# A change to a kernel

A Trainium2 kernel in Tile. Each change is traced through the code before it is run; then its result is given, and at the end why.

## The inputs

From the reference program:

~~~python
D_MODEL = 1024
BATCH = 1
SEQ = 512
DEPTH = 2
DEC_BATCH = 1
DEC_SEQ = 64
PAST_LEN = 512
CHUNK = 64
Q_BLOCK = 128
SB_HEADS = 4
SB_HD = 64
SB_W = SB_HEADS * SB_HD
GLA_HEADS = 4
GLA_DK = 32
GLA_DV = 64
GLA_QK_W = GLA_HEADS * GLA_DK
GLA_W = GLA_HEADS * GLA_DV
GLA_GATE_RANK = 16
GLA_TAU = 16.0
GLA_BLOCK = 16
MLA_HEADS = 8
MLA_Q_LORA = 256
MLA_KV_LORA = 128
MLA_NOPE = 64
MLA_ROPE = 32
MLA_V = 64
MLA_W = MLA_HEADS * MLA_V
ROPE_THETA = 10000.0
MIX_W = SB_W + GLA_W + MLA_W
N_IN = 3 * SB_W + 2 * GLA_QK_W + 2 * GLA_W + GLA_GATE_RANK + MLA_Q_LORA + MLA_KV_LORA + MLA_ROPE
MEM_LEN = 256
MEM_HEADS = 4
MEM_HD = 128
MEM_W = MEM_HEADS * MEM_HD
D_FF = -(-8 * D_MODEL // (3 * 256)) * 256
NORM_EPS = 1e-6
kernel_name = 'hybrid_sb_gla_mla_stream_step'
~~~

The reference program's inputs, by name, type and shape:

~~~text
x_prompt: float32 [1, 512, 1024]
x_sample: float32 [1, 64, 1024]
mem_prompt: float32 [1, 256, 1024]
cache_sb_k: float32 [2, 1, 512, 4, 64]
cache_sb_v: float32 [2, 1, 512, 4, 64]
state_gla: float32 [2, 1, 4, 32, 64]
cache_mla_latent: float32 [2, 1, 512, 128]
cache_mla_krope: float32 [2, 1, 512, 32]
cache_mem_k: float32 [2, 1, 256, 4, 128]
cache_mem_v: float32 [2, 1, 256, 4, 128]
g_mix_norm: float32 [2, 1024]
w_in: float32 [2, 1024, 1968]
w_gla_gate: float32 [2, 16, 128]
b_gla_gate: float32 [2, 128]
g_gla_out: float32 [2, 64]
g_sb_out: float32 [2, 64]
g_cq: float32 [2, 256]
w_uq: float32 [2, 256, 768]
g_qn: float32 [2, 64]
g_qr: float32 [2, 32]
g_kr: float32 [2, 32]
g_ckv: float32 [2, 128]
w_ukv: float32 [2, 128, 1024]
g_kn: float32 [2, 64]
g_mla_out: float32 [2, 64]
w_out: float32 [2, 1024, 1024]
g_cross_norm: float32 [2, 1024]
g_mem_norm: float32 [2, 1024]
w_cq: float32 [2, 1024, 512]
w_ck: float32 [2, 1024, 512]
w_cv: float32 [2, 1024, 512]
g_cqn: float32 [2, 128]
g_ckn: float32 [2, 128]
w_co: float32 [2, 512, 1024]
g_ffn_norm: float32 [2, 1024]
w_gate: float32 [2, 1024, 2816]
w_up: float32 [2, 1024, 2816]
w_down: float32 [2, 2816, 1024]
~~~

## The kernel

This version passes the check below. Parts that the changes do not touch are left out, as marked.

~~~python
from contextlib import ExitStack
import numpy as np
import concourse.bass as bass
import concourse.tile as tile
from concourse import mybir
from concourse.masks import make_identity
from concourse._compat import with_exitstack
F32 = mybir.dt.float32
F32R = mybir.dt.float32r
U32 = mybir.dt.uint32
AF = mybir.ActivationFunctionType
ALU = mybir.AluOpType
AX = mybir.AxisListType
DEPTH = 2
D = 1024
NP = 512
NS = 64
T = NP + NS
PAST = 512
HF = T // 2
KD = D // 128
D_FF = 2816
MEM = 256
EPS = 1e-6
TILES = [(0, 128), (128, 128), (256, 128), (384, 128), (512, 64)]
BIGN = 2304
MLA_SCALE = 96 ** -0.5
MEM_SCALE = 128 ** -0.5
GLA_SCALE = 32 ** -0.5
FFN_GROUPS = [(0, 3), (3, 3), (6, 3), (9, 2)]
@with_exitstack
def tile_hybrid(ctx, tc, ins, outs):
    nc = tc.nc
    I = ins
    (y_p, y_s, o_kp, o_vp, o_sp, o_latp, o_krp, o_mk, o_mv, o_ks, o_vs, o_ss, o_lats, o_krs) = outs
    const = ctx.enter_context(tc.tile_pool(name="const", bufs=1))
    wp = ctx.enter_context(tc.tile_pool(name="wp", bufs=2))
    bp = ctx.enter_context(tc.tile_pool(name="bp", bufs=12))
    up = ctx.enter_context(tc.tile_pool(name="up", bufs=3))
    sp = ctx.enter_context(tc.tile_pool(name="sp", bufs=8))
    pp = ctx.enter_context(tc.tile_pool(name="pp", bufs=1, space=bass.MemoryType.PSUM))
    uid = [0]
    phase = ["in"]
    UB = {"u": 3, "j": 2, "kp": 2, "sg": 2, "R": 1, "oS": 2}
    WB = {"wH": 3, "wL": 3}
    PB = {"D": 3, "S": 2, "T": 2, "O": 1}
    def nm(s):
        uid[0] += 1
        return f"{phase[0]}.{s}_{uid[0]}"
    def big(dt=F32, name="b"):
        return bp.tile([128, BIGN], dt, tag="big", name=nm(name))
    def big4(dt=F32, name="b"):
        return big(dt, name).rearrange("p (a t) -> p a t", t=T)
    def u(tag="u", name=None):
        return up.tile([128, T], F32, tag=tag, name=nm(name or tag), bufs=UB[tag])
    def pt4(name="pt"):
        return up.tile([128, 1024], F32, tag="pt", name=nm(name), bufs=2)
    def small(n, tag="s"):
        return sp.tile([128, 8], F32, tag=tag, name=nm(tag), bufs=8 if tag == "s" else 1)[:, :n]
    def small4():
        return sp.tile([128, 128], F32, tag="s4", name=nm("s4"), bufs=2)
    def ps_(tag):
        return pp.tile([128, 512], F32, tag=tag, name=nm(tag), bufs=PB[tag])
    def cst(shape, name, dt=F32):
        return const.tile(shape, dt, tag=name, name=name)
    TABLES = {AF.Ln: "natural_log_exp_and_others", AF.Exp: "natural_log_exp_and_others",
              AF.Sigmoid: "sigmoid_and_others", AF.Silu: "silu_and_others"}
    held = {"set": None, "load": None, "users": []}
    def behind(ins, earlier):
        tc.add_manual_dep(ins, earlier.name,
                          mybir.DependencyInfo(mybir.DependencyClass.NoSync, mybir.DependencyReason.DATA),
                          reason="one table set at a time")
    def act(out, in_, func, **kw):
        name = TABLES.get(func)
        if name is not None and name != held["set"]:
            load = nc.scalar.preload_act_table_set(name).ins
            for i in held["users"]:
                behind(load, i)
            held.update(set=name, load=load, users=[load])
        ins = nc.scalar.activation(out, in_, func, **kw).ins
        if name is not None:
            behind(ins, held["load"])
            held["users"].append(ins)
    def copyA(out, in_, scale=None):
        if scale is None:
            act(out, in_, AF.Copy)
        else:
            act(out, in_, AF.Identity, scale=scale)
    def tt(out, a, b, op, eng=None):
        (eng or nc.vector).tensor_tensor(out, a, b, op=op)
    def stt(out, a, s, b, op0, op1):
        nc.vector.scalar_tensor_tensor(out, a, s, b, op0=op0, op1=op1)
    MUL, ADD, SUB = ALU.mult, ALU.add, ALU.subtract
    X = const.tile([128, KD, T], F32, tag="X", name="X")
# ... lines 95 to 103 left out
    bd64 = cst([128, 128], "bd64")
# ... lines 105 to 109 left out
    eps1 = cst([128, 1], "eps1")
# ... lines 111 to 125 left out
    rC = cst([128, 5, 16], "rC")
    rS = cst([128, 5, 32], "rS")
    for tab, src in ((rC, I["rope_cos"][:, 0:16]), (rS, I["rope_sin"])):
        nc.sync.dma_start(tab[:, 0:4, :], src[0:512].rearrange("(t p) c -> p t c", p=128))
        nc.sync.dma_start(tab[0:64, 4, :], src[512:576])
    grow = u("u", "grow")[0:84, 0:128]
    nc.vector.memset(grow, 1.0)
    for r0, g in ((0, "g_mix_norm"), (16, "g_cross_norm"), (32, "g_ffn_norm"), (48, "g_mem_norm")):
# ... lines 134 to 137 left out
    for r0, g in ((72, "g_sb_out"), (74, "g_gla_out"), (76, "g_mla_out")):
# ... lines 139 to 141 left out
    nc.sync.dma_start(grow[80:82, 0:64], I["g_kn"])
    gT = cst([128, 84], "gT")
    ps = ps_("T")
    nc.tensor.transpose(ps[:, 0:84], grow, ident[0:84, 0:84])
    nc.vector.tensor_copy(gT, ps[:, 0:84])
    nc.vector.tensor_tensor(gT[:, 78:80], gT[:, 78:80], gT[:, 80:82], op=ALU.mult)
    def layer_gains(l):
        g = up.tile([128, 192], F32, tag="gb", name=nm("gb"), bufs=1)
        c = 0
        for name, n in (("g_ckv", 128), ("g_kr", 32), ("g_qr", 32)):
            nc.sync.dma_start(g[:, c:c + n], I[name][l:l + 1, :].broadcast_to([128, n]))
            c += n
        return g
    def rstd_small(ss, inv_n):
        nc.vector.tensor_scalar(ss, ss, inv_n, EPS, op0=MUL, op1=ADD)
        rows, n = ss.shape[0], ss.shape[1]
        nc.gpsimd.tensor_tensor(ss, ss, mhalf[0:rows, 0:n], op=ALU.pow)
    def rstd_act(ss, inv_n):
        act(ss, ss, AF.Ln, scale=inv_n, bias=eps1[0:ss.shape[0]])
        act(ss, ss, AF.Exp, scale=-0.5)
    def load_w(src, kt, n, src2=None, by="m"):
        n1 = n
        if src2 is not None:
            n += src2.shape[1]
        raw = wp.tile([128, 2048], F32, tag="wraw", name=nm("wraw"), bufs=2)[:, :kt * n].rearrange("p (k n) -> p k n", n=n)
        nc.sync.dma_start(raw[:, :, 0:n1], src.rearrange("(k p) n -> p k n", p=128))
        if src2 is not None:
            nc.sync.dma_start(raw[:, :, n1:n], src2.rearrange("(k p) n -> p k n", p=128))
        parts = []
        if by == "m":
            pc = min(n, 1024 // kt // 128 * 128)
            cuts = [(slice(0, kt), slice(c, min(c + pc, n))) for c in range(0, n, pc)]
        else:
            pk = min(kt, 1024 // n)
            cuts = [(slice(k, min(k + pk, kt)), slice(0, n)) for k in range(0, kt, pk)]
        for ks, cs in cuts:
            nk, ncol = ks.stop - ks.start, cs.stop - cs.start
            H, L = (wp.tile([128, 1024], F32R, tag=tag, name=nm(tag), bufs=WB[tag])[:, 0:nk * ncol].rearrange(
                "p (k n) -> p k n", n=ncol) for tag in ("wH", "wL"))
            copyA(H, raw[:, ks, cs])
            tt(L, raw[:, ks, cs], H, SUB)
            parts.append((H, L))
        if by == "m":
            return [lambda k, c0, c1, i=i: parts[c0 // pc][i][:, k, c0 % pc:c0 % pc + c1 - c0] for i in range(2)]
        return [lambda k, c0, c1, i=i: parts[k // pk][i][:, k % pk, c0:c1] for i in range(2)]
    def mm(out, l, r, first=True, last=True):
        nc.tensor.matmul(out, lhsT=l, rhs=r, start=first, stop=last)
    def mm3(out, lH, lL, rH, rL, first, last):
        mm(out, lH, rH, first, False)
        mm(out, lH, rL, False, False)
        mm(out, lL, rH, False, last)
    def tr(out, in_):
        n = in_.shape[0]
        nc.tensor.transpose(out, in_, ident[0:n, 0:n])
    def ws(w, m0, kt, aH, aL, evac):
        wH, wL = w
        for a in range(2):
            cs = slice(a * HF, (a + 1) * HF)
            d = ps_("D")[:, 0:HF]
            for k in range(kt):
                mm3(d, wH(k, m0, m0 + 128), wL(k, m0, m0 + 128), aH(k)[:, cs], aL(k)[:, cs], k == 0, k == kt - 1)
            evac(a, cs, d)
    def split_to(src, H, L):
        copyA(H, src)
        tt(L, src, H, SUB)
    def rstd_bcast(acc, ones, r, scale=1.0):
        for a in range(2):
            cs = slice(a * HF, (a + 1) * HF)
            d = ps_("T")[:, 0:HF]
            mm(d, ones, acc[:, cs])
            act(r[:, cs], d, AF.Ln, scale=scale, bias=eps1)
        act(r, r, AF.Exp, scale=-0.5)
    class XNorm:
        def __init__(self, g0):
            self.g0 = g0
            self.H = [big4(F32R, "hH"), big4(F32R, "hH")]
            self.L = [big4(F32R, "hL"), big4(F32R, "hL")]
            self.acc = None
        def add(self, k):
            g = gT[:, self.g0 + k:self.g0 + k + 1]
            copyA(self.h(k), X[:, k, :], scale=g)
            stt(self.l(k), X[:, k, :], g, self.h(k), MUL, SUB)
            s = u()
            act(s, X[:, k, :], AF.Square)
            if k == 0:
                self.acc = s
            else:
                tt(s, s, self.acc, ADD, nc.gpsimd)
                self.acc = s
            if k == KD - 1:
                self.R = u("R")
                rstd_bcast(self.acc, ones_x, self.R)
        def h(self, k):
            return self.H[k // 4][:, k % 4, :]
        def l(self, k):
            return self.L[k // 4][:, k % 4, :]
    def o_norm(o, ones, gcol, dest=None, extra=None, scale=1.0):
        s = u()
        act(s, o, AF.Square)
        r = u()
        rstd_bcast(s, ones, r, scale)
        if dest is None:
            dest = r
        stt(dest, o, gT[:, gcol:gcol + 1], r, MUL, MUL)
        if extra is not None:
            tt(dest, dest, extra, MUL)
        return dest
    def x_add(k):
        def evac(a, cs, d):
            tt(X[:, k, cs], X[:, k, cs], d, ADD)
        return evac
# ... lines 253 to 262 left out
    def memory_kv(l, out):
        phase[0] = f"mem{l}"
        H = big(F32R, "mH")[:, 0:KD * MEM].rearrange("p (k c) -> p k c", c=MEM)
        L = big(F32R, "mL")[:, 0:KD * MEM].rearrange("p (k c) -> p k c", c=MEM)
# ... lines 267 to 285 left out
        kv = big(name="mkv")
# ... lines 287 to 323 left out
    def layer(l, xn):
        wi = I["w_in"][l]
        gbl = layer_gains(l)
        phase[0] = f"win{l}"
        Rn = small(5, "Rn")
        pt = ps_("T")
        for t, (r0, rn) in enumerate(TILES):
# ... lines 331 to 354 left out
            def ev(a, cs, d):
                tt(qp[0:64, 2 * p, cs], d[0:64], xn.R[0:64, cs], MUL)
                tt(qp[64:128, 2 * p + 1, cs], d[64:128], xn.R[64:128, cs], MUL)
            ws(w, p * 128, KD, xn.h, xn.l, ev)
        def ka1(t, r0, rn, ps):
            kn = u("j")[0:rn, 0:256]
            copyA(kn, ps, scale=Rn[0:rn, t:t + 1])
            dst = o_kp[l, 0, r0:r0 + rn] if t < 4 else o_ks[l, 0]
            nc.sync.dma_start(dst.rearrange("p h d -> p (h d)"), kn)
            return kn
        def ka2(t, r0, rn, kn):
            pt = ps_("T")
            for p in range(2):
                tr(pt[:, p * 128:p * 128 + rn], kn[:, p * 128:(p + 1) * 128])
            nc.vector.tensor_copy(sbk[:, :, r0:r0 + rn], pt[:, 0:256].rearrange("p (a c) -> p a c", c=128)[:, :, 0:rn])
        nat(256, 256, ka1, ka2)
        def va1(t, r0, rn, ps):
            copyA(sbv[0:rn, t, :], ps, scale=Rn[0:rn, t:t + 1])
            dst = o_vp[l, 0, r0:r0 + rn] if t < 4 else o_vs[l, 0]
            nc.sync.dma_start(dst.rearrange("p h d -> p (h d)"), sbv[0:rn, t, :])
# ... lines 375 to 384 left out
        st = {}
        def rest():
            phase[0] = f"win{l}"
            G = st["G"] = big4(name="G")
# ... lines 389 to 395 left out
            def vg1(t, r0, rn, ps):
                copyA(vg[0:rn, t, :], ps, scale=Rn[0:rn, t:t + 1])
# ... lines 398 to 402 left out
            krn = st["krn"] = up.tile([128, 288], F32, tag="krn", name=nm("krn"), bufs=1).rearrange("p (t c) -> p t c", c=32)
            def lat_T(src, rn, c0):
                pt = ps_("D")
                tr(pt[:, 0:rn], src)
                copyA(lat[:, 0, c0:c0 + rn], pt[:, 0:rn])
                tt(lat[:, 1, c0:c0 + rn], pt[:, 0:rn], lat[:, 0, c0:c0 + rn], SUB)
# ... lines 409 to 435 left out
                def ev(a, cs, d):
                    tt(G[:, 2 + p, cs], d, xn.R[:, cs], MUL)
                    s = u()[:, 0:HF]
                    act(s, G[:, 2 + p, cs], AF.Sigmoid)
                    tt(G[:, 2 + p, cs], G[:, 2 + p, cs], s, MUL, nc.gpsimd)
# ... lines 441 to 466 left out
        oSB = []
        def sb():
            for p in range(2):
                oS = u("oS")
                oSB.append(oS)
                for i in range(4):
                    phase[0] = f"sb{l}"
                    n = 128 * (i + 1)
                    PT = pt4("PT").rearrange("p (h c) -> p h c", h=2)
                    for hh in range(2):
                        h = 2 * p + hh
                        ps = ps_("S")[:, 0:n]
                        mm(ps, qp[:, h, i * 128:(i + 1) * 128], sbk[:, p, 0:n])
                        kp = u("kp")[:, 0:n]
                        sg = u("sg")[:, 0:n]
                        act(kp, ps, AF.Sigmoid, scale=-0.125)
                        act(sg, ps, AF.Sigmoid, scale=0.125)
                        for tl, fill in ((kp, 1.0), (sg, 0.0)):
                            nc.gpsimd.affine_select(tl[:, n - 128:n], tl[:, n - 128:n], pattern=[[-1, 128]],
                                                    compare_op=ALU.is_gt, fill=fill, base=0, channel_multiplier=1)
                        nc.vector.tensor_tensor_scan(kp[:, ::-1], kp[:, ::-1], zero1.broadcast_to([128, n]), 1.0,
                                                     op0=MUL, op1=ADD)
                        tt(sg[:, 0:n - 1], sg[:, 0:n - 1], kp[:, 1:n], MUL)
                        pt = ps_("T")[:, 0:n]
                        for j in range(i + 1):
                            tr(pt[:, j * 128:(j + 1) * 128], sg[:, j * 128:(j + 1) * 128])
                        if hh:
                            copyA(PT[:, hh, 0:n], pt)
                        else:
                            nc.vector.tensor_copy(PT[:, hh, 0:n], pt)
                    po = ps_("O")[:, 0:128]
                    for j in range(i + 1):
                        for hh in range(2):
                            h = 2 * p + hh
                            mm(po[hh * 64:hh * 64 + 64, :], sbv[:, j, h * 64:h * 64 + 64],
                               PT[:, hh, j * 128:(j + 1) * 128], j == 0, j == i)
                    copyA(oS[:, i * 128:(i + 1) * 128], po)
                    yield
                phase[0] = f"sb{l}"
                psp = ps_("S")
                psn = ps_("S")[:, 0:64]
                for hh in range(2):
                    q = qp[:, 2 * p + hh, 512:576]
                    mm(psp[hh * 64:hh * 64 + 64, :], q, sbk[:, p, T:T + 512])
                    mm(psn[hh * 64:hh * 64 + 64, :], q, sbk[:, p, 512:576])
                kp = u("kp")
                sg = u("sg")
                for tl, sc in ((kp, -0.125), (sg, 0.125)):
                    act(tl[:, 0:512], psp, AF.Sigmoid, scale=sc)
                    act(tl[:, 512:576], psn, AF.Sigmoid, scale=sc)
                for tl, fill in ((kp, 1.0), (sg, 0.0)):
                    for hh in range(2):
                        nc.gpsimd.affine_select(tl[hh * 64:hh * 64 + 64, 512:576], tl[hh * 64:hh * 64 + 64, 512:576],
                                                pattern=[[-1, 64]], compare_op=ALU.is_gt, fill=fill, base=0,
                                                channel_multiplier=1)
                nc.vector.tensor_tensor_scan(kp[:, ::-1], kp[:, ::-1], zero1.broadcast_to([128, T]), 1.0, op0=MUL, op1=ADD)
                tt(sg[:, 0:T - 1], sg[:, 0:T - 1], kp[:, 1:T], MUL)
                sample_pv(sg, lambda j, h: sbv[:, 5 + j, h * 64:h * 64 + 64],
                          lambda h: sbv[0:64, 4, h * 64:h * 64 + 64], p, oS)
                yield
        def sample_pv(pr, vpast, vnew, p, oS, r0=0):
            PT = pt4("PT")
            pt = ps_("T")
            for j in range(4):
                tr(pt[:, j * 128:(j + 1) * 128], pr[:, j * 128:(j + 1) * 128])
            nc.vector.tensor_copy(PT[:, 0:512], pt)
            pt = ps_("T")
            tr(pt[0:64, 0:128], pr[:, 512:576])
            copyA(PT[r0:r0 + 64, 512:640], pt[0:64, 0:128])
            po = ps_("O")[:, 0:64]
            for j in range(5):
                for hh in range(2):
                    h = 2 * p + hh
                    c = j * 128 + hh * 64
                    if j < 4:
                        mm(po[hh * 64:hh * 64 + 64, :], vpast(j, h), PT[:, c:c + 64], j == 0, False)
                    else:
                        mm(po[hh * 64:hh * 64 + 64, :], vnew(h), PT[r0:r0 + 64, c:c + 64], False, True)
            copyA(oS[:, 512:576], po)
        weave(sb(), 2, rest(), 1)
        mixH, mixL = [big4(F32R, "mixH")], [big4(F32R, "mixL")]
        def mix_put(i, v):
            split_to(v, mixH[i // 4][:, i % 4, :], mixL[i // 4][:, i % 4, :])
        G, vgx, vg, vga, lat, krn, cT = (st[x] for x in ("G", "vgx", "vg", "vga", "lat", "krn", "cT"))
        def gla():
            phase[0] = f"gla{l}"
            wg = small4()[0:16]
            agT = u("j", "agT")[0:16]
            Dp = vgx[:, 1360:1624].rearrange("p (d n) -> p d n", n=33)
            Ds = vgx[:, 1624:1944].rearrange("p (d n) -> p d n", n=5)
            Usf = vgx[:, 1944:2264]
            Us = Usf.rearrange("p (d n) -> p d n", n=5)
            s0 = small4()[:, 0:64]
            la, ed, eb, enb = u("kp", "la"), u("sg", "ed"), u("sg", "eb"), u("j", "enb")
            nc.sync.dma_start(wg, I["w_gla_gate"][l])
            nc.sync.dma_start(s0, I["state_gla"][l, 0].rearrange("h k v -> (h k) v"))
            pt = ps_("T")
            for t, (r0, rn) in enumerate(TILES[:4]):
                tr(pt[0:16, r0:r0 + rn], vga[0:rn, t, :])
            copyA(agT[:, 0:512], pt[0:16, :])
            pt = ps_("T")
            tr(pt[0:16, 0:64], vga[0:64, 4, :])
            copyA(agT[:, 512:576], pt[0:16, 0:64])
            bias = gT[:, 68 + l:69 + l]
            for a in range(2):
                cs = slice(a * HF, (a + 1) * HF)
                d = ps_("T")[:, 0:HF]
                mm(d, wg, agT[:, cs])
                act(la[:, cs], d, AF.Abs, bias=bias)
                nc.vector.tensor_scalar(ed[:, cs], d, bias, 0.0, op0=ADD, op1=ALU.min)
            act(la, la, AF.Exp, scale=-1.0)
            act(la, la, AF.Ln, bias=one1)
            tt(ed, ed, la, SUB)
            b = la
            scanm = u("kp", "scanm")
            nc.gpsimd.memset(scanm, 1.0)
            nc.gpsimd.memset(scanm.rearrange("p (n c) -> p n c", c=16)[:, :, 0:1], 0.0)
            nc.vector.tensor_tensor_scan(b, scanm, ed, 0.0, op0=MUL, op1=ADD)
# ... lines 585 to 603 left out
            U = Uf.rearrange("p (d n) -> p d n", n=33)
# ... lines 605 to 628 left out
            for c in range(8):
                sl = Uf[:, c * 264:(c + 1) * 264]
                nc.vector.tensor_tensor_scan(sl, Dp.rearrange("p d n -> p (d n)"), sl, 0.0, op0=MUL, op1=ADD)
            nc.vector.tensor_tensor_scan(Usf, Ds.rearrange("p d n -> p (d n)"), Usf, 0.0, op0=MUL, op1=ADD)
            sf = small4()
            nc.gpsimd.tensor_copy(sf[:, 0:64], U[:, :, 32])
            nc.gpsimd.tensor_copy(sf[:, 64:128], Us[:, :, 4])
            nc.sync.dma_start(o_sp[l, 0].rearrange("h k v -> (h k) v"), sf[:, 0:64])
            nc.sync.dma_start(o_ss[l, 0].rearrange("h k v -> (h k) v"), sf[:, 64:128])
            oG = [u("oS", "oG"), u("oS", "oG")]
            for t, (r0, rn) in enumerate(TILES):
                phase[0] = f"gla{l}"
                nb = rn // 16
                ps = ps_("S").rearrange("p (h c) -> p h c", c=128)
                mm(ps[0:rn, :, 0:rn], kt[:, r0:r0 + rn], qtx[:, :, r0:r0 + rn])
                at = u()[:, 0:512].rearrange("p (h c) -> p h c", c=128)
                nc.gpsimd.memset(at[0:rn, :, 0:rn], 0.0)
                nc.vector.copy_predicated(at[0:rn, :, 0:rn], trilm[0:rn, 0:rn].unsqueeze(1).broadcast_to([rn, 4, rn]),
                                          ps[0:rn, :, 0:rn])
                po = ps_("O").rearrange("p (h c) -> p h c", c=128)
                for h in range(4):
                    mm(po[0:64, h, 0:rn], vg[0:rn, t, h * 64:h * 64 + 64], at[0:rn, h, 0:rn], h == 0, False)
                for n in range(nb):
                    S = U[:, :, 8 * t + n] if t < 4 else Us[:, :, n]
                    mm(po[0:64, :, 16 * n:16 * n + 16], S, qtx[:, :, r0 + 16 * n:r0 + 16 * n + 16], False, n == nb - 1)
                for p in range(2):
                    copyA(oG[p][0:64, r0:r0 + rn], po[0:64, 2 * p, 0:rn])
                    nc.vector.tensor_copy(oG[p][64:128, r0:r0 + rn], po[0:64, 2 * p + 1, 0:rn])
                yield
            phase[0] = f"gla{l}"
            for p in range(2):
                mix_put(2 + p, o_norm(oG[p], bd64, 74 + l, extra=G[:, 2 + p, :]))
            yield
        qT = [big4(name="qT"), big4(name="qT")]
        def mlaq():
            w = load_w(I["w_uq"][l], 2, 768, by="k")
            late = None
            for t, (r0, rn) in enumerate(TILES):
                for a in range(2):
                    phase[0] = f"mlaq{l}"
                    d = ps_("D")[0:rn, 0:384]
                    for k in range(2):
                        mm3(d, cT[:, k, r0:r0 + rn], cT[:, 2 + k, r0:r0 + rn],
                            w[0](k, a * 384, (a + 1) * 384), w[1](k, a * 384, (a + 1) * 384), k == 0, k == 1)
                    s = small(8)[0:rn]
                    sq = u("j")[0:rn, 0:384]
                    act(sq, d, AF.Square)
                    s3 = sq.rearrange("p (h c) -> p h c", c=96)
                    nc.vector.tensor_reduce(s[:, 0:4], s3[:, :, 0:64], axis=AX.X, op=ADD)
                    nc.vector.tensor_reduce(s[:, 4:8], s3[:, :, 64:96], axis=AX.X, op=ADD)
                    nc.vector.tensor_scalar(s[:, 0:4], s[:, 0:4], 0.5, None, op0=MUL)
                    rstd_act(s, 1.0 / 32)
                    d3 = d.rearrange("p (h c) -> p h c", c=96)
                    q3 = s3
                    qf = q3[:, :, 64:96]
                    tt(qf, d3[:, :, 64:96], s[:, 4:8].unsqueeze(2).broadcast_to([rn, 4, 32]), MUL)
                    tt(qf, qf, gbl[0:rn, 160:192].unsqueeze(1).broadcast_to([rn, 4, 32]), MUL)
                    tt(q3[:, :, 0:64], d3[:, :, 0:64], s[:, 0:4].unsqueeze(2).broadcast_to([rn, 4, 64]), MUL)
                    qs = small4()[0:rn].rearrange("p (h c) -> p h c", c=32)
                    for b in range(2):
                        tt(qs[:, :, b * 16:b * 16 + 16], qf[:, :, (1 - b) * 16:(1 - b) * 16 + 16],
                           rS[0:rn, t, b * 16:b * 16 + 16].unsqueeze(1).broadcast_to([rn, 4, 16]), MUL, nc.gpsimd)
                    for b in range(2):
                        qh = qf[:, :, b * 16:b * 16 + 16]
                        tt(qh, qh, rC[0:rn, t, :].unsqueeze(1).broadcast_to([rn, 4, 16]), MUL)
                    tt(qf, qf, qs, ADD)
                    if late is not None:
                        late()
                    late = lambda r0=r0, rn=rn, a=a, q3=q3: qtr(r0, rn, a, q3)
                    yield
            late()
        def qtr(r0, rn, a, q3):
            pt = ps_("D").rearrange("p (h c) -> p h c", c=128)
            for h in range(4):
                tr(pt[0:96, h, 0:rn], q3[:, h, :])
            copyA(qT[a][0:96, :, r0:r0 + rn], pt[0:96, :, 0:rn], scale=gT[0:96, 78 + l:79 + l])
        wkv = [None]
        def kv_tile(c0, rn, kr, kT, kc, vdst):
            if wkv[0] is None:
                wkv[0] = load_w(I["w_ukv"][l], 1, 1024, by="k")
            w = wkv[0]
            pr = ps_("D")
            tr(pr[0:32, 0:rn], kr)
            for g in range(2):
                dst = kT[g][64:96, :, kc:kc + rn]
                src = pr[0:32, 0:rn].unsqueeze(1).broadcast_to([32, 4, rn])
                if g:
                    nc.vector.tensor_copy(dst, src)
                else:
                    copyA(dst, src)
            ks = []
            for a in range(2):
                d = ps_("D")[0:rn]
                mm3(d, lat[:, 0, c0:c0 + rn], lat[:, 1, c0:c0 + rn],
                    w[0](0, a * 512, (a + 1) * 512), w[1](0, a * 512, (a + 1) * 512), True, True)
                d3 = d.rearrange("p (h c) -> p h c", c=128)
                s = u("j")[0:rn, 0:256].rearrange("p (h c) -> p h c", c=64)
                act(s, d3[:, :, 0:64], AF.Square)
                q = small(4)[0:rn]
                nc.vector.tensor_reduce(q, s, axis=AX.X, op=ADD)
                rstd_act(q, 1.0 / 64)
                tt(s, d3[:, :, 0:64], q.unsqueeze(2).broadcast_to([rn, 4, 64]), MUL)
                vd = vdst[a] if isinstance(vdst, list) else vdst[:, a * 256:(a + 1) * 256]
                copyA(vd.rearrange("p (h c) -> p h c", c=64), d3[:, :, 64:128])
                ks.append(s.rearrange("p h c -> p (h c)"))
            def late():
                for a in range(2):
                    pt = ps_("D").rearrange("p (h c) -> p h c", c=128)
                    for p in range(2):
                        tr(pt[:, p, 0:rn], ks[a][:, p * 128:(p + 1) * 128])
                    copyA(kT[a][0:64, 0:4:2, kc:kc + rn], pt[0:64, 0:2, 0:rn])
                    nc.vector.tensor_copy(kT[a][0:64, 1:4:2, kc:kc + rn], pt[64:128, 0:2, 0:rn])
            return late
        kTp = [big4(name="kTp"), big4(name="kTp")]
        vp = big4(name="vp")
        def kvp():
            late = None
            for t in range(4):
                phase[0] = f"mlak{l}"
                nl = kv_tile(t * 128, 128, krn[:, t, :], kTp, t * 128, vp[:, t, 0:512])
                if late is not None:
                    late()
                late = nl
                yield
            phase[0] = f"mlak{l}"
            late()
            yield
        def chain2(*gs):
            for g in gs:
                yield from g
        def sb_norms():
            phase[0] = f"sb{l}"
            for p in range(2):
                mix_put(p, o_norm(oSB[p], bd64, 72 + l))
            yield
        weave(chain2(sb_norms(), gla()), 1, chain2(mlaq(), kvp()), 1)
        kTs = [big4(name="kTs"), big4(name="kTs")]
        vsb = big(name="vs")
        vs = vsb[:, 0:2048].rearrange("p (t c) -> p t c", c=512)
        def kvs():
            late = None
            for t in range(5):
                phase[0] = f"mlak{l}"
                if t < 4:
                    nl = kv_tile(T + t * 128, 128, krn[:, 5 + t, :], kTs, t * 128, vs[:, t, 0:512])
                else:
                    nl = kv_tile(512, 64, krn[0:64, 4, :], kTs, 512, [vsb[a * 64:a * 64 + 64, 2048:2304] for a in range(2)])
                if late is not None:
                    late()
                late = nl
                yield
            phase[0] = f"mlak{l}"
            late()
            yield
        def softmax(ps, pr, scale, mask=None):
            s = small(3)
            nc.vector.reduce_max(s[:, 0:1], ps, axis=AX.X)
            nc.vector.tensor_scalar(s[:, 1:2], s[:, 0:1], -scale, None, op0=MUL)
            act(pr, ps, AF.Exp, bias=s[:, 1:2], scale=scale, accum_out=s[:, 2:3])
            nc.vector.reciprocal(s[:, 0:1], s[:, 2:3])
            nc.vector.tensor_scalar(pr, pr, s[:, 0:1], None, op0=MUL)
        oM = big4(name="oM")
        def mlap():
            for p in range(4):
                oS = oM[:, p, :]
                for i in range(4):
                    phase[0] = f"mlap{l}"
                    n = 128 * (i + 1)
                    PT = pt4("PT").rearrange("p (h c) -> p h c", h=2)
                    for hh in range(2):
                        h = 2 * p + hh
                        ps = ps_("S")[:, 0:n]
                        mm(ps, qT[h // 4][0:96, h % 4, i * 128:(i + 1) * 128], kTp[h // 4][0:96, h % 4, 0:n])
                        nc.vector.memset(ps[0:64, n - 64:n], -1e30)
                        pr = u("sg", "pr")[:, 0:n]
                        softmax(ps, pr, MLA_SCALE)
                        pt = ps_("T")[:, 0:n]
                        for j in range(i + 1):
                            tr(pt[:, j * 128:(j + 1) * 128], pr[:, j * 128:(j + 1) * 128])
                        if hh:
                            nc.vector.tensor_copy(PT[:, hh, 0:n], pt)
                        else:
                            copyA(PT[:, hh, 0:n], pt)
                    po = ps_("O")[:, 0:128]
                    for j in range(i + 1):
                        for hh in range(2):
                            h = 2 * p + hh
                            mm(po[hh * 64:hh * 64 + 64, :], vp[:, j, h * 64:h * 64 + 64],
                               PT[:, hh, j * 128:(j + 1) * 128], j == 0, j == i)
                    copyA(oS[:, i * 128:(i + 1) * 128], po)
                    yield
        weave(mlap(), 2, kvs(), 1)
        def mlas():
            for p in range(4):
                phase[0] = f"mlas{l}"
                oS = oM[:, p, :]
                psp = ps_("S")
                psn = ps_("S")[:, 0:64]
                for hh in range(2):
                    h = 2 * p + hh
                    q = qT[h // 4][0:96, h % 4, 512:576]
                    k = kTs[h // 4][0:96, h % 4, :]
                    rows = slice(hh * 64, hh * 64 + 64)
                    mm(psp[rows, :], q, k[:, 0:512])
                    mm(psn[rows, :], q, k[:, 512:576])
                s = small(6)
                nc.vector.reduce_max(s[:, 0:1], psp, axis=AX.X)
                nc.vector.reduce_max(s[:, 1:2], psn, axis=AX.X)
                tt(s[:, 0:1], s[:, 0:1], s[:, 1:2], ALU.max)
                nc.vector.tensor_scalar(s[:, 1:2], s[:, 0:1], -MLA_SCALE, None, op0=MUL)
                pr = u("sg", "pr")
                act(pr[:, 0:512], psp, AF.Exp, bias=s[:, 1:2], scale=MLA_SCALE, accum_out=s[:, 2:3])
                act(pr[:, 512:576], psn, AF.Exp, bias=s[:, 1:2], scale=MLA_SCALE, accum_out=s[:, 3:4])
                tt(s[:, 2:3], s[:, 2:3], s[:, 3:4], ADD)
                nc.vector.reciprocal(s[:, 0:1], s[:, 2:3])
                nc.vector.tensor_scalar(pr, pr, s[:, 0:1], None, op0=MUL)
                sample_pv(pr, lambda j, h: vs[:, j, h * 64:h * 64 + 64],
                          lambda h: vsb[64 * (h // 4):64 * (h // 4) + 64, 2048 + (h % 4) * 64:2112 + (h % 4) * 64],
                          p, oS, 64 * (p // 2))
                yield
        def mix_end():
            for p, _ in enumerate(mlas()):
                phase[0] = f"mlas{l}"
                if p == 0:
                    mixH.append(big4(F32R, "mixH"))
                    mixL.append(big4(F32R, "mixL"))
                mix_put(4 + p, o_norm(oM[:, p, :], bd64, 76 + l))
                yield
        mem = {}
        weave(memory_kv(l, mem), 2, mix_end(), 1)
        phase[0] = f"wout{l}"
        xc = XNorm(16 + 8 * l)
        for c in range(4):
            w = load_w(I["w_out"][l, :, c * 256:(c + 1) * 256], KD, 256)
            for m in range(2):
                ws(w, m * 128, KD, lambda k: mixH[k // 4][:, k % 4, :], lambda k: mixL[k // 4][:, k % 4, :],
                   x_add(2 * c + m))
                xc.add(2 * c + m)
        phase[0] = f"cross{l}"
        mkT, mv = mem["k"], mem["v"]
        skv = big(name="skv")
        skT = skv[:, 0:1024].rearrange("p (h c) -> p h c", c=MEM)
        sv = skv[:, 1024:2048].rearrange("p (t c) -> p t c", c=512)
        sk = pt4("sk").rearrange("p (t c) -> p t c", c=512)
        nc.sync.dma_start(sk, I["cache_mem_k"][l, 0].rearrange("(t p) h d -> p t (h d)", p=128))
        nc.sync.dma_start(sv, I["cache_mem_v"][l, 0].rearrange("(t p) h d -> p t (h d)", p=128))
        for t in range(2):
            pt = ps_("T")
            for h in range(4):
                tr(pt[:, h * 128:(h + 1) * 128], sk[:, t, h * 128:(h + 1) * 128])
            copyA(skT[:, :, t * 128:(t + 1) * 128], pt.rearrange("p (h c) -> p h c", c=128))
        qc = big4(name="qc")
        oc = {}
        def cq(c):
            w = load_w(I["w_cq"][l, :, c * 256:(c + 1) * 256], KD, 256)
            for m in range(2):
                phase[0] = f"cross{l}"
                o = u("oS")
                ws(w, m * 128, KD, xc.h, xc.l, lambda a, cs, d: tt(o[:, cs], d, xc.R[:, cs], MUL))
                o_norm(o, ones_x, 70 + l, qc[:, 2 * c + m, :], scale=8.0)
                yield
        def ca(hp):
            for t in range(5):
                phase[0] = f"cross{l}"
                ps = ps_("S")
                if t < 4:
                    for hh in range(2):
                        mm(ps[:, hh * 256:(hh + 1) * 256], qc[:, 2 * hp + hh, t * 128:(t + 1) * 128], mkT[:, 2 * hp + hh, :])
                    n, nh = 512, 2
                else:
                    for hh in range(2):
                        mm(ps[hh * 64:hh * 64 + 64, 0:256], qc[:, 2 * hp + hh, 512:576], skT[:, 2 * hp + hh, :])
                    n, nh = 256, 1
                s = small(6)
                p3 = ps[:, 0:n].rearrange("p (h c) -> p h c", c=256)
                nc.vector.tensor_reduce(s[:, 0:nh], p3, axis=AX.X, op=ALU.max)
                nc.vector.tensor_scalar(s[:, 2:2 + nh], s[:, 0:nh], -MEM_SCALE, None, op0=MUL)
                pr = u("sg", "pr")[:, 0:n]
                for hh in range(nh):
                    act(pr[:, hh * 256:(hh + 1) * 256], ps[:, hh * 256:(hh + 1) * 256], AF.Exp,
                                         bias=s[:, 2 + hh:3 + hh], scale=MEM_SCALE, accum_out=s[:, 4 + hh:5 + hh])
                nc.vector.reciprocal(s[:, 0:nh], s[:, 4:4 + nh])
                pr3 = pr.rearrange("p (h c) -> p h c", c=256)
                tt(pr3, pr3, s[:, 0:nh].unsqueeze(2).broadcast_to([128, nh, 256]), MUL)
                pt = ps_("T")[:, 0:n]
                for j in range(n // 128):
                    tr(pt[:, j * 128:(j + 1) * 128], pr[:, j * 128:(j + 1) * 128])
                PT = pt4("PT")[:, 0:n]
                copyA(PT, pt)
                if not oc:
                    oc["H"] = big4(F32R, "ocH")
                    oc["L"] = big4(F32R, "ocL")
                po = ps_("O")
                if t < 4:
                    for hh in range(2):
                        for j in range(2):
                            mm(po[:, hh * 128:(hh + 1) * 128], mv[:, j, (2 * hp + hh) * 128:(2 * hp + hh + 1) * 128],
                               PT[:, (2 * hh + j) * 128:(2 * hh + j + 1) * 128], j == 0, j == 1)
                    po3 = po[:, 0:256].rearrange("p (h c) -> p h c", c=128)
                else:
                    for hh in range(2):
                        for j in range(2):
                            mm(po[:, hh * 64:(hh + 1) * 64], sv[:, j, (2 * hp + hh) * 128:(2 * hp + hh + 1) * 128],
                               PT[:, j * 128 + hh * 64:j * 128 + hh * 64 + 64], j == 0, j == 1)
                    po3 = po[:, 0:128].rearrange("p (h c) -> p h c", c=64)
                cs = slice(TILES[t][0], TILES[t][0] + TILES[t][1])
                split_to(po3, oc["H"][:, 2 * hp:2 * hp + 2, cs], oc["L"][:, 2 * hp:2 * hp + 2, cs])
                yield
        run(cq(0))
        weave(ca(0), 2, cq(1), 1)
        run(ca(1))
        xf = XNorm(32 + 8 * l)
        for c in range(2):
            w = load_w(I["w_co"][l, :, c * 512:(c + 1) * 512], 4, 512)
            for m in range(4):
                ws(w, m * 128, 4, lambda k: oc["H"][:, k, :], lambda k: oc["L"][:, k, :], x_add(4 * c + m))
                xf.add(4 * c + m)
        phase[0] = f"ffn{l}"
        nxt = None
        for gi, (c0, ncnk) in enumerate(FFN_GROUPS):
            phase[0] = f"ffn{l}"
            sl = [big4(F32R, "act") for _ in range(3 if ncnk > 2 else 2)]
            aH = lambda k: sl[0][:, k, :] if k < 4 else sl[2][:, k - 4, :]
            aL = lambda k: sl[1][:, k, :] if k < 4 else sl[2][:, k - 2, :]
            for c in range(ncnk):
                cc = (c0 + c) * 256
                w_g = load_w(I["w_gate"][l, :, cc:cc + 256], KD, 256)
                w_u = load_w(I["w_up"][l, :, cc:cc + 256], KD, 256)
                for m in range(2):
                    s = u("kp", "gate")
                    v = u("oS", "up")
                    def eg(a, cs, d):
                        tt(s[:, cs], d, xf.R[:, cs], MUL)
                        act(s[:, cs], s[:, cs], AF.Silu)
                    ws(w_g, m * 128, KD, xf.h, xf.l, eg)
                    ws(w_u, m * 128, KD, xf.h, xf.l, lambda a, cs, d: tt(v[:, cs], d, xf.R[:, cs], MUL))
                    tt(s, s, v, MUL, nc.gpsimd)
                    split_to(s, aH(2 * c + m), aL(2 * c + m))
            kt = 2 * ncnk
            last = gi == len(FFN_GROUPS) - 1
            if last and l + 1 < DEPTH:
                nxt = XNorm(8 * (l + 1))
            for c in range(4):
                w = load_w(I["w_down"][l, c0 * 256:c0 * 256 + kt * 128, c * 256:(c + 1) * 256], kt, 256)
                for m in range(2):
                    ws(w, m * 128, kt, aH, aL, x_add(2 * c + m))
                    if nxt is not None:
                        nxt.add(2 * c + m)
        return nxt
    def run(g):
        for _ in g:
            pass
    def weave(a, na, b, nb):
        live = [[a, na], [b, nb]]
        while live:
            for x in list(live):
                for _ in range(x[1]):
                    try:
                        next(x[0])
                    except StopIteration:
                        live.remove(x)
                        break
    xn = XNorm(0)
    for k in range(KD):
        xn.add(k)
    for l in range(DEPTH):
        xn = layer(l, xn)
    phase[0] = "out"
    for t, (c0, n) in enumerate(TILES):
        y = pt4("y")
        for i in range(0, KD, 4):
            d = ps_("T")
            for j in range(4):
                tr(d[0:n, j * 128:(j + 1) * 128], X[:, i + j, c0:c0 + n])
            if i:
                nc.vector.tensor_copy(y[0:n, i * 128:(i + 4) * 128], d[0:n])
# ... lines 1005 to 1007 left out
_INS = ['x_prompt', 'x_sample', 'mem_prompt', 'cache_sb_k', 'cache_sb_v', 'state_gla', 'cache_mla_latent',
        'cache_mla_krope', 'cache_mem_k', 'cache_mem_v', 'g_mix_norm', 'w_in', 'w_gla_gate', 'b_gla_gate',
        'g_gla_out', 'g_sb_out', 'g_cq', 'w_uq', 'g_qn', 'g_qr', 'g_kr', 'g_ckv', 'w_ukv', 'g_kn', 'g_mla_out',
        'w_out', 'g_cross_norm', 'g_mem_norm', 'w_cq', 'w_ck', 'w_cv', 'g_cqn', 'g_ckn', 'w_co', 'g_ffn_norm',
        'w_gate', 'w_up', 'w_down']
_OUTS = [(1, 512, 1024), (1, 64, 1024), (2, 1, 512, 4, 64), (2, 1, 512, 4, 64), (2, 1, 4, 32, 64), (2, 1, 512, 128),
         (2, 1, 512, 32), (2, 1, 256, 4, 128), (2, 1, 256, 4, 128), (2, 1, 64, 4, 64), (2, 1, 64, 4, 64),
         (2, 1, 4, 32, 64), (2, 1, 64, 128), (2, 1, 64, 32)]
def _rope_tables():
    half = 16
    freqs = (np.float32(10000.0) ** (-np.arange(half, dtype=np.float32) / np.float32(half))).astype(np.float32)
    ang = (np.arange(T, dtype=np.float32)[:, None] * freqs[None, :]).astype(np.float32).astype(np.float64)
    c, s = np.cos(ang).astype(np.float32), np.sin(ang).astype(np.float32)
    return np.concatenate([c, c], 1), np.concatenate([-s, s], 1)
def kernel(**inputs):
# ... lines 1023 to 1029 left out
    for name, a in host.items():
        arrays[f"in_{name}_dram"] = a
        ins[name] = nc.dram_tensor(f"in_{name}_dram", a.shape, mybir.dt.from_np(a.dtype), kind="ExternalInput").ap()
    for i, shape in enumerate(_OUTS):
        outs.append(nc.dram_tensor(f"out_{i}_dram", shape, F32, kind="ExternalOutput").ap())
# ... lines 1035 to 1039 left out
~~~

## The check

Each version is built for the chip and then run in the instruction-level simulator with its race detector on. The run must end, and the outputs must be finite and agree with the reference within bounds. A version can fail by a data race, a semaphore race, a deadlock, NaN or inf, wrong values, a read of memory that it has not written, or a refusal by the build. The simulator fills memory that was never written with NaN and refuses most reads of bytes that still belong to an earlier tile. Tile gives a tile its slot at its first write; tiles of one tag take their slots in the order in which the code first writes them, while other ready work may be reordered; a deadlock over slots is found when the kernel is built. The race detector takes semaphore waits and drains, with what follows from them, as order. Queue order serves between TensorE's matmuls and transposes, except in the row-tile case below; on another engine it does not order a compute instruction's write after an earlier compute instruction's read, whatever the distance. It also counts as data races, when nothing orders them, two engines on one PSUM bank and 32-partition quadrant, reads included; two matmuls from different row tiles of one tiling mode into one bank and quadrant; and two Pool instructions in which different Q7 cores both read or both write the same 16 partitions, the cores being counted from each operand's start partition. A wait on an engine's compute instruction covers its earlier compute instructions. Most reads of SBUF or PSUM bytes last written under another tensor's name are refused, padding included.

## Change 1, to the kernel above

~~~diff
--- before.py
+++ after.py
@@ -43,6 +43,7 @@
     phase = ["in"]
     UB = {"u": 3, "j": 2, "kp": 2, "sg": 2, "R": 1, "oS": 2}
     WB = {"wH": 3, "wL": 3}
+    RB, RC, RD, RE = (2, 3), (1, 1), (1, 1), (1, 2)
     PB = {"D": 3, "S": 2, "T": 2, "O": 1}
     def nm(s):
         uid[0] += 1
@@ -156,9 +157,6 @@
         nc.vector.tensor_scalar(ss, ss, inv_n, EPS, op0=MUL, op1=ADD)
         rows, n = ss.shape[0], ss.shape[1]
         nc.gpsimd.tensor_tensor(ss, ss, mhalf[0:rows, 0:n], op=ALU.pow)
-    def rstd_act(ss, inv_n):
-        act(ss, ss, AF.Ln, scale=inv_n, bias=eps1[0:ss.shape[0]])
-        act(ss, ss, AF.Exp, scale=-0.5)
     def load_w(src, kt, n, src2=None, by="m"):
         n1 = n
         if src2 is not None:
@@ -543,11 +541,53 @@
                     else:
                         mm(po[hh * 64:hh * 64 + 64, :], vnew(h), PT[r0:r0 + 64, c:c + 64], False, True)
             copyA(oS[:, 512:576], po)
-        weave(sb(), 2, rest(), 1)
-        mixH, mixL = [big4(F32R, "mixH")], [big4(F32R, "mixL")]
-        def mix_put(i, v):
-            split_to(v, mixH[i // 4][:, i % 4, :], mixL[i // 4][:, i % 4, :])
-        G, vgx, vg, vga, lat, krn, cT = (st[x] for x in ("G", "vgx", "vg", "vga", "lat", "krn", "cT"))
+        qT = [big4(name="qT"), big4(name="qT")]
+        def mlaq():
+            w = load_w(I["w_uq"][l], 2, 768, by="k")
+            late = None
+            cT = st["cT"]
+            for a in range(2):
+                for t, (r0, rn) in enumerate(TILES):
+                    phase[0] = f"mlaq{l}"
+                    d = ps_("D")[0:rn, 0:384]
+                    for k in range(2):
+                        mm3(d, cT[:, k, r0:r0 + rn], cT[:, 2 + k, r0:r0 + rn],
+                            w[0](k, a * 384, (a + 1) * 384), w[1](k, a * 384, (a + 1) * 384), k == 0, k == 1)
+                    s = small(8)[0:rn]
+                    sq = u("j")[0:rn, 0:384]
+                    act(sq, d, AF.Square)
+                    s3 = sq.rearrange("p (h c) -> p h c", c=96)
+                    nc.vector.tensor_reduce(s[:, 0:4], s3[:, :, 0:64], axis=AX.X, op=ADD)
+                    nc.vector.tensor_reduce(s[:, 4:8], s3[:, :, 64:96], axis=AX.X, op=ADD)
+                    nc.vector.tensor_scalar(s[:, 0:4], s[:, 0:4], 0.5, None, op0=MUL)
+                    rstd_small(s, 1.0 / 32)
+                    d3 = d.rearrange("p (h c) -> p h c", c=96)
+                    q3 = s3
+                    qf = q3[:, :, 64:96]
+                    tt(qf, d3[:, :, 64:96], s[:, 4:8].unsqueeze(2).broadcast_to([rn, 4, 32]), MUL)
+                    tt(qf, qf, gbl[0:rn, 160:192].unsqueeze(1).broadcast_to([rn, 4, 32]), MUL)
+                    tt(q3[:, :, 0:64], d3[:, :, 0:64], s[:, 0:4].unsqueeze(2).broadcast_to([rn, 4, 64]), MUL)
+                    qs = small4()[0:rn].rearrange("p (h c) -> p h c", c=32)
+                    for b in range(2):
+                        tt(qs[:, :, b * 16:b * 16 + 16], qf[:, :, (1 - b) * 16:(1 - b) * 16 + 16],
+                           rS[0:rn, t, b * 16:b * 16 + 16].unsqueeze(1).broadcast_to([rn, 4, 16]), MUL, nc.gpsimd)
+                    for b in range(2):
+                        qh = qf[:, :, b * 16:b * 16 + 16]
+                        tt(qh, qh, rC[0:rn, t, :].unsqueeze(1).broadcast_to([rn, 4, 16]), MUL)
+                    tt(qf, qf, qs, ADD)
+                    if late is not None:
+                        late()
+                    late = lambda r0=r0, rn=rn, a=a, q3=q3: qtr(r0, rn, a, q3)
+                    yield
+            late()
+        def qtr(r0, rn, a, q3):
+            pt = ps_("D").rearrange("p (h c) -> p h c", c=128)
+            for h in range(4):
+                tr(pt[0:96, h, 0:rn], q3[:, h, :])
+            copyA(qT[a][0:96, :, r0:r0 + rn], pt[0:96, :, 0:rn], scale=gT[0:96, 78 + l:79 + l])
+        weave(sb(), *RB, chain2(rest(), mlaq()))
+        mix = big4(name="mix")
+        G, vgx, vg, vga, lat, krn = (st[x] for x in ("G", "vgx", "vg", "vga", "lat", "krn"))
         def gla():
             phase[0] = f"gla{l}"
             wg = small4()[0:16]
@@ -657,51 +697,8 @@
                 yield
             phase[0] = f"gla{l}"
             for p in range(2):
-                mix_put(2 + p, o_norm(oG[p], bd64, 74 + l, extra=G[:, 2 + p, :]))
+                o_norm(oG[p], bd64, 74 + l, mix[:, 2 + p, :], G[:, 2 + p, :])
             yield
-        qT = [big4(name="qT"), big4(name="qT")]
-        def mlaq():
-            w = load_w(I["w_uq"][l], 2, 768, by="k")
-            late = None
-            for t, (r0, rn) in enumerate(TILES):
-                for a in range(2):
-                    phase[0] = f"mlaq{l}"
-                    d = ps_("D")[0:rn, 0:384]
-                    for k in range(2):
-                        mm3(d, cT[:, k, r0:r0 + rn], cT[:, 2 + k, r0:r0 + rn],
-                            w[0](k, a * 384, (a + 1) * 384), w[1](k, a * 384, (a + 1) * 384), k == 0, k == 1)
-                    s = small(8)[0:rn]
-                    sq = u("j")[0:rn, 0:384]
-                    act(sq, d, AF.Square)
-                    s3 = sq.rearrange("p (h c) -> p h c", c=96)
-                    nc.vector.tensor_reduce(s[:, 0:4], s3[:, :, 0:64], axis=AX.X, op=ADD)
-                    nc.vector.tensor_reduce(s[:, 4:8], s3[:, :, 64:96], axis=AX.X, op=ADD)
-                    nc.vector.tensor_scalar(s[:, 0:4], s[:, 0:4], 0.5, None, op0=MUL)
-                    rstd_act(s, 1.0 / 32)
-                    d3 = d.rearrange("p (h c) -> p h c", c=96)
-                    q3 = s3
-                    qf = q3[:, :, 64:96]
-                    tt(qf, d3[:, :, 64:96], s[:, 4:8].unsqueeze(2).broadcast_to([rn, 4, 32]), MUL)
-                    tt(qf, qf, gbl[0:rn, 160:192].unsqueeze(1).broadcast_to([rn, 4, 32]), MUL)
-                    tt(q3[:, :, 0:64], d3[:, :, 0:64], s[:, 0:4].unsqueeze(2).broadcast_to([rn, 4, 64]), MUL)
-                    qs = small4()[0:rn].rearrange("p (h c) -> p h c", c=32)
-                    for b in range(2):
-                        tt(qs[:, :, b * 16:b * 16 + 16], qf[:, :, (1 - b) * 16:(1 - b) * 16 + 16],
-                           rS[0:rn, t, b * 16:b * 16 + 16].unsqueeze(1).broadcast_to([rn, 4, 16]), MUL, nc.gpsimd)
-                    for b in range(2):
-                        qh = qf[:, :, b * 16:b * 16 + 16]
-                        tt(qh, qh, rC[0:rn, t, :].unsqueeze(1).broadcast_to([rn, 4, 16]), MUL)
-                    tt(qf, qf, qs, ADD)
-                    if late is not None:
-                        late()
-                    late = lambda r0=r0, rn=rn, a=a, q3=q3: qtr(r0, rn, a, q3)
-                    yield
-            late()
-        def qtr(r0, rn, a, q3):
-            pt = ps_("D").rearrange("p (h c) -> p h c", c=128)
-            for h in range(4):
-                tr(pt[0:96, h, 0:rn], q3[:, h, :])
-            copyA(qT[a][0:96, :, r0:r0 + rn], pt[0:96, :, 0:rn], scale=gT[0:96, 78 + l:79 + l])
         wkv = [None]
         def kv_tile(c0, rn, kr, kT, kc, vdst):
             if wkv[0] is None:
@@ -726,7 +723,7 @@
                 act(s, d3[:, :, 0:64], AF.Square)
                 q = small(4)[0:rn]
                 nc.vector.tensor_reduce(q, s, axis=AX.X, op=ADD)
-                rstd_act(q, 1.0 / 64)
+                rstd_small(q, 1.0 / 64)
                 tt(s, d3[:, :, 0:64], q.unsqueeze(2).broadcast_to([rn, 4, 64]), MUL)
                 vd = vdst[a] if isinstance(vdst, list) else vdst[:, a * 256:(a + 1) * 256]
                 copyA(vd.rearrange("p (h c) -> p h c", c=64), d3[:, :, 64:128])
@@ -753,15 +750,13 @@
             phase[0] = f"mlak{l}"
             late()
             yield
-        def chain2(*gs):
-            for g in gs:
-                yield from g
         def sb_norms():
             phase[0] = f"sb{l}"
             for p in range(2):
-                mix_put(p, o_norm(oSB[p], bd64, 72 + l))
+                o_norm(oSB[p], bd64, 72 + l, mix[:, p, :])
             yield
-        weave(chain2(sb_norms(), gla()), 1, chain2(mlaq(), kvp()), 1)
+        mem = {}
+        weave(chain2(sb_norms(), gla()), *RC, memory_kv(l, mem))
         kTs = [big4(name="kTs"), big4(name="kTs")]
         vsb = big(name="vs")
         vs = vsb[:, 0:2048].rearrange("p (t c) -> p t c", c=512)
@@ -789,9 +784,9 @@
             nc.vector.tensor_scalar(pr, pr, s[:, 0:1], None, op0=MUL)
         oM = big4(name="oM")
         def mlap():
-            for p in range(4):
-                oS = oM[:, p, :]
-                for i in range(4):
+            for i in range(4):
+                for p in range(4):
+                    oS = oM[:, p, :]
                     phase[0] = f"mlap{l}"
                     n = 128 * (i + 1)
                     PT = pt4("PT").rearrange("p (h c) -> p h c", h=2)
@@ -817,7 +812,7 @@
                                PT[:, hh, j * 128:(j + 1) * 128], j == 0, j == i)
                     copyA(oS[:, i * 128:(i + 1) * 128], po)
                     yield
-        weave(mlap(), 2, kvs(), 1)
+        weave(mlap(), *RD, chain2(kvp(), kvs()))
         def mlas():
             for p in range(4):
                 phase[0] = f"mlas{l}"
@@ -846,24 +841,31 @@
                           lambda h: vsb[64 * (h // 4):64 * (h // 4) + 64, 2048 + (h % 4) * 64:2112 + (h % 4) * 64],
                           p, oS, 64 * (p // 2))
                 yield
+        mixH, mixL = [], []
+        def mix_put(i, v):
+            if i % 4 == 0:
+                mixH.append(big4(F32R, "mixH"))
+                mixL.append(big4(F32R, "mixL"))
+            split_to(v, mixH[i // 4][:, i % 4, :], mixL[i // 4][:, i % 4, :])
         def mix_end():
             for p, _ in enumerate(mlas()):
                 phase[0] = f"mlas{l}"
-                if p == 0:
-                    mixH.append(big4(F32R, "mixH"))
-                    mixL.append(big4(F32R, "mixL"))
                 mix_put(4 + p, o_norm(oM[:, p, :], bd64, 76 + l))
                 yield
-        mem = {}
-        weave(memory_kv(l, mem), 2, mix_end(), 1)
+        def wout(half, done):
+            for c in range(2):
+                w = load_w(I["w_out"][l, half * 512:(half + 1) * 512, c * 512:(c + 1) * 512], 4, 512)
+                for m in range(4):
+                    phase[0] = f"wout{l}"
+                    ws(w, m * 128, 4, lambda k: mixH[half][:, k, :], lambda k: mixL[half][:, k, :], x_add(4 * c + m))
+                    done(4 * c + m)
+                    yield
+        for i in range(4):
+            mix_put(i, mix[:, i, :])
+        weave(mix_end(), *RE, wout(0, lambda k: None))
         phase[0] = f"wout{l}"
         xc = XNorm(16 + 8 * l)
-        for c in range(4):
-            w = load_w(I["w_out"][l, :, c * 256:(c + 1) * 256], KD, 256)
-            for m in range(2):
-                ws(w, m * 128, KD, lambda k: mixH[k // 4][:, k % 4, :], lambda k: mixL[k // 4][:, k % 4, :],
-                   x_add(2 * c + m))
-                xc.add(2 * c + m)
+        run(wout(1, xc.add))
         phase[0] = f"cross{l}"
         mkT, mv = mem["k"], mem["v"]
         skv = big(name="skv")
@@ -935,7 +937,7 @@
                 split_to(po3, oc["H"][:, 2 * hp:2 * hp + 2, cs], oc["L"][:, 2 * hp:2 * hp + 2, cs])
                 yield
         run(cq(0))
-        weave(ca(0), 2, cq(1), 1)
+        weave(ca(0), 2, 1, cq(1))
         run(ca(1))
         xf = XNorm(32 + 8 * l)
         for c in range(2):
@@ -978,7 +980,10 @@
     def run(g):
         for _ in g:
             pass
-    def weave(a, na, b, nb):
+    def chain2(*gs):
+        for g in gs:
+            yield from g
+    def weave(a, na, nb, b):
         live = [[a, na], [b, nb]]
         while live:
             for x in list(live):
~~~

### Trace

1. The hunks in order.
- Constants `RB, RC, RD, RE = (2, 3), (1, 1), (1, 1), (1, 2)`: weave ratios.
- `rstd_act` is removed; its two callers now use `rstd_small` (VectorE, then GpSimd `pow` with `mhalf`).
- `mlaq`, `qtr` and `qT` (two `big` tiles) move ahead of `sb`'s weave and run behind `rest()`; the loops are swapped to `a` outer, `t` inner. A new `big` tile `mix` appears.
- `gla` writes `mix[:, 2 + p, :]` through `o_norm`; `sb_norms` writes `mix[:, p, :]`.
- `memory_kv` is woven with `sb_norms`/`gla`; `chain2` moves to the outer scope.
- `mlap` loops become `i` outer, `p` inner, woven 1:1 with `chain2(kvp(), kvs())`; touches `kTp`, `vp`, tags "S", "T", "O", "D".
- `mix_put` allocates `mixH`/`mixL` at `i % 4 == 0`; `wout(half, done)` splits `w_out` by rows; `wout(0)` is woven with `mix_end`.
- `weave` takes `(a, na, nb, b)`; the `ca`/`cq` call is adapted.

2. Do the calls fit the new signature? `weave(sb(), *RB, chain2(...))` gives na=2, nb=3, b=the chain. `weave(ca(0), 2, 1, cq(1))` keeps the old 2:1. `chain2` is defined before `layer(l, xn)` is called. `cT = st["cT"]` runs at the first `next` of `mlaq`, after `rest()` is exhausted, so the key exists.

3. `weave` body: `live = [[a, na], [b, nb]]`, and `for x in list(live)` advances `a` first. In `weave(mlap(), *RD, chain2(kvp(), kvs()))`, a is `mlap` with na=1, b is the chain with nb=1. The order of tracing is A1, B1, A2, B2, and so on.

4. Who writes `kTp` and `vp`? `kTp = [big4(name="kTp"), big4(name="kTp")]` and `vp = big4(name="vp")` only declare tiles. The writers are in `kv_tile`: rows 64:96 by `dst = kT[g][64:96, :, kc:kc + rn]`, values by `copyA(vd.rearrange(...), d3[:, :, 64:128])`, and rows 0:64 only in the returned `late()`: `copyA(kT[a][0:64, 0:4:2, kc:kc + rn], ...)` and its VectorE twin. In the old code `kvp()` ran to its end inside `weave(chain2(sb_norms(), gla()), 1, chain2(mlaq(), kvp()), 1)`, before `mlap` began. That weave now holds `memory_kv` instead, and `kvp` appears only in the weave with `mlap`.

5. `kvp` by hand. B1: t=0, `kv_tile(0, 128, ...)` writes `kTp[0..1][64:96, :, 0:128]` and `vp[:, 0, 0:512]`; `late` is None. B2: t=1, writes columns 128:256 of rows 64:96, then `late()` of t=0 writes rows 0:64, columns 0:128. B3: late of t=1. B4: late of t=2. B5: late of t=3. B6 to B11 are `kvs`.

6. `mlap` by hand. A1: i=0, p=0, n=128, hh=0, h=0: `mm(ps, qT[0][0:96, 0, 0:128], kTp[0][0:96, 0, 0:128])`. This matmul is traced before B1. At that point no instruction has written `kTp[0]`; it has had no first write and so no slot-giving instruction ahead of this read. Is there any line that closes this? `wkv`, `kv_tile` and `late` are all fully printed and run only under `kvp`/`kvs`; `kvs` writes `kTs`, `vs`, `vsb`. No other printed line names `kTp`. The read has no producer before it in program order, so no read-after-write dependency ties it to B1 or B2; the later writes are instead writes after this read. The same step reads `vp[:, 0, 0:64]` in `mm(po[...], vp[:, j, h * 64:h * 64 + 64], ...)`, also before B1. A1 reads bytes that `kTp` and `vp` never wrote.

7. A2: i=0, p=1, h=2,3, traced after B1 but before B2. It reads `kTp[0][0:96, 2, 0:128]`: rows 64:96 are written by B1, rows 0:64 come only with B2's `late()`. This is a second read of unwritten bytes, in a tile that does have a slot by then. The `big` tag has 12 slots, reused many times by this phase (`hH`, `hL`, `qp`, `G`, `qT`, `mH` and others), so rows 0:64 hold an earlier tile's data or were never written.

8. The later trips. A3 (i=0, p=2) follows B2: `kTp[1][0:96, 0, 0:128]` is complete. A5 (i=1, n=256) needs late of t=1 at B3, which precedes it. A9 (i=2, n=384) needs B4; A13 (i=3, n=512) needs B5; A16 likewise. So only A1 and A2 run ahead of their producers, in each layer, starting at l=0.

9. Could slot handling turn step 6 into a build stop? A1's matmul reads a tile whose first write, B1's `copyA(dst, src)`, comes later. What the builder does with a read ahead of the first write is not in the printed lines, and the Trainium skill does not say. A2's read has no such question: the tile is placed by B1 and rows 0:64 are read without a writer.

10. `mlaq` beside `sb`. Tag "j" has 2 buffers: each step takes one `sq`, and the previous `q3` is released by `late()` in the same step, so two are live at most; `sb` uses "kp", "sg", "oS", not "j". `qtr` takes "D" (3 banks) beside `d`. `qT[0]` and `qT[1]` add up to two `big` slots while `qp`, `sbk`, `sbv` and the tiles of `rest` are live; swapping to `a` outer delays `qT[1]`'s first write. The full count of `big` tiles depends on `rest` and `nat`, partly left out.

11. `rstd_small(s, ...)` with `s` of shape [rn, 8] reads `mhalf[0:rows, 0:8]`; the definition of `mhalf` is left out, so its width cannot be checked. The arithmetic matches: `ss * inv_n + EPS` to the power −0.5 against exp(−0.5·ln(ss·inv_n + eps)). `s` lies in SBUF, legal for GpSimd.

12. `gla` beside `memory_kv`: both are partly left out; shared tags and the `big` count (`mH`, `mL`, `mkv`, `mix`, `qT`, `G`, `lat`) cannot be totalled. `o_norm(oG[p], bd64, 74 + l, mix[:, 2 + p, :], G[:, 2 + p, :])` binds `dest` and `extra` in the right positions. All four columns of `mix` are written before the `mix_put` loop.

13. `wout`. `load_w(src[512, 512], 4, 512)`: raw is 2048 columns, `pc = min(512, 256) = 256`, two parts of 4×256 = 1024, m0 = 384 maps to part 1, offset 128. Half 0 uses `mixH[0]` (i=0), half 1 `mixH[1]` (appended at i=4 in `mix_end`, finished before `run(wout(1, xc.add))`). `x_add` adds each half once into `X[:, 4c+m]`, and `xc.add` follows the second add for k = 0..7 in order. The sum equals the old one.

14. Weighing. The read of `kTp` and `vp` at A1, and of `kTp[0]` rows 0:64 at A2, precedes its writers on every schedule, because the order is fixed by tracing. A slot deadlock on `big` would be met earlier, at build, but it rests on lines left out; a refusal over the read ahead of the first write rests on what the builder does. On the printed lines the version is expected to build and then stop at the first score matmul of `mlap` in layer 0, on a read of memory not written under that tile's name.

Verdict before the run: it reads memory that it has not written, or goes out of bounds (chance of passing: 3 in 100).

### Result

The version read memory that it had not written, or went out of bounds.

~~~text
RuntimeError: Attempt to read data for sbuf tensor mlaq0.kTp_333_2296 (id: 207) accessed memory that's potentially conflicting with
  - gla0.U_362_2381 (line 52, id: 228)
~~~

## Trying a fix

Steps 6 and 7 found this: `kTp_333_2296` (id 207) is `mlap`'s score operand, read at A1 or A2 before `kv_tile` and `late()` fill it; its bytes still belong to `gla0.U_362_2381` (id 228). Repair must trace two `kvp` steps before A1, preserving the weave.

~~~diff
--- before.py
+++ after.py
@@ -813,5 +813,8 @@
                     copyA(oS[:, i * 128:(i + 1) * 128], po)
                     yield
-        weave(mlap(), *RD, chain2(kvp(), kvs()))
+        kv = chain2(kvp(), kvs())
+        for _ in range(2):
+            next(kv)
+        weave(mlap(), *RD, kv)
         def mlas():
             for p in range(4):
~~~

Two leading steps finish `kTp` columns 0:128 and `vp` tile 0 before A1. B3, B4 and B5 then precede A2, A3 and A4, ahead of their readers at A5, A9 and A13. Tag "big" is the risk: `qT`, `kTp` and `kTs` (two each), `vp`, `vsb`, `oM`, `mix`, `lat` and likely one memory tile make 12 of 12. The failing version built with that set, so a pass is likely; later woven `wout` could still hide a fault. Chance of passing: 84 in 100.

The patched version passed the check.

The run confirms that two leading `kvp` steps cure the fault and that nothing behind it fails; the patched version was not run on a chip. It gives up weaving those two steps with `mlap`. The first try's "must trace two `kvp` steps" is too strong: one would do if t=0's `late()` ran within it. The memory tile in its count of 12 was a guess at left-out lines. The printed lines show no second place to mend.

## Why change 1 failed

The deciding rule is the check's: most reads of SBUF or PSUM bytes last written under another tensor's name are refused, this one included. Tile derives a read's wait from writes already traced; a write traced later can only wait for that read. Before the change, `kvp` finished in the weave before `mlap`, and that protected both `kTp` and `vp`. In the failing version no dependency orders the early reads after their writers, so a chip could use stale bytes as keys and values (not run).

The trace in hindsight. Steps 6 and 7 decided it. The result settles step 9, which rested on unknown builder behaviour: the build accepted the early read, and the simulator refused a read of `kTp`, A1's or A2's. It narrows step 7's alternative to an earlier tile's data. Steps 10 to 12 rested on left-out lines. No slot deadlock on `big` arose, and the patched version keeps `rstd_small`, `mix` and `wout` unchanged, so those doubts close for the simulator. The unwritten `vp` read of step 6 is also absent from the patched version.

To carry over. When a producer generator is moved into the same `weave` as its consumer, write out the traced order step by step and check that every region the first consumer steps read is already written, counting writes deferred by a `late()` callback one step later.
